# RMS-norm factor of the block outputs: column sums, root, inverse and spread replaced by a ones-matmul and in-place root and reciprocal in PSUM

A Trainium2 kernel in raw Bass, reviewed for correctness before it was run.

## The reference

~~~python
import math
import jax, jax.numpy as jnp
from jax import lax
import numpy as np
D_MODEL = 1024
BATCH = 1
SEQ = 512
DEPTH = 1
N_HEADS = 8
HEAD_DIM = 64
ATT_WIDTH = N_HEADS * HEAD_DIM
PATTERNS = ((128, 1), (512, 4), (2048, 16))
SSM_GROUPS = 16
SSM_GROUP_CH = 16
SSM_WIDTH = SSM_GROUPS * SSM_GROUP_CH
SSM_STATE = 64
D_FF = 2048
CONV_W = 3
IN_WIDTH = 3 * ATT_WIDTH + SSM_WIDTH + 2 * D_MODEL
EPS = 1e-6
NEG_INF = -1e30
def _rmsnorm(x, g):
    x32 = x.astype(jnp.float32)
    y = x32 * lax.rsqrt(jnp.mean(x32 * x32, axis=-1, keepdims=True) + EPS)
    return y.astype(x.dtype) * g
def _modulate(x, g, shift, scale):
    return _rmsnorm(x, g) * (1 + scale[:, None, :]) + shift[:, None, :]
def _alibi_slopes():
    return np.array([2.0 ** (-8.0 * (h + 1) / N_HEADS) for h in range(N_HEADS)], dtype=np.float32)
def _dilated_window_attention(q, k, v, slopes, window, dilation):
    b, s, h, hd = q.shape
    w = window // dilation
    L = s // dilation
    nb = -(-L // w)
    Lp = nb * w
    X = b * dilation
    def to_sub(t):
        t = t.reshape(b, L, dilation, h, hd).transpose(0, 2, 3, 1, 4)
        return t.reshape(X, h, L, hd)
    qs, ks, vs = to_sub(q), to_sub(k), to_sub(v)
    qb = jnp.pad(qs, ((0, 0), (0, 0), (0, Lp - L), (0, 0))).reshape(X, h, nb, w, hd)
    kp = jnp.pad(ks, ((0, 0), (0, 0), (w, Lp - L), (0, 0)))
    vp = jnp.pad(vs, ((0, 0), (0, 0), (w, Lp - L), (0, 0)))
    kb = jnp.concatenate([kp[:, :, :Lp].reshape(X, h, nb, w, hd),
                          kp[:, :, w:].reshape(X, h, nb, w, hd)], axis=3)
    vb = jnp.concatenate([vp[:, :, :Lp].reshape(X, h, nb, w, hd),
                          vp[:, :, w:].reshape(X, h, nb, w, hd)], axis=3)
    a_idx = np.arange(w)[:, None]
    j_idx = np.arange(2 * w)[None, :]
    dist = (w + a_idx - j_idx).astype(np.float32)
    kpos = np.arange(nb)[:, None, None] * w - w + j_idx[None]
    valid = (dist[None] >= 0) & (dist[None] <= w) & (kpos >= 0)
    bias = -(slopes[:, None, None] * dilation) * dist[None]
    scale = HEAD_DIM ** -0.5
    sc = jnp.einsum('xhnqd,xhnkd->xhnqk', qb, kb).astype(jnp.float32) * scale
    sc = jnp.where(valid, sc + bias[:, None], NEG_INF)
    m = jnp.max(sc, axis=-1, keepdims=True)
    p = jnp.exp(sc - m)
    den = jnp.sum(p, axis=-1, keepdims=True)
    o = jnp.einsum('xhnqk,xhnkd->xhnqd', p, vb.astype(jnp.float32)) / den
    lse = (m + jnp.log(den))[..., 0]
    o = o.reshape(X, h, Lp, hd)[:, :, :L].reshape(b, dilation, h, L, hd)
    o = o.transpose(0, 3, 1, 2, 4).reshape(b, s, h, hd)
    lse = lse.reshape(X, h, Lp)[:, :, :L].reshape(b, dilation, h, L)
    lse = lse.transpose(0, 3, 1, 2).reshape(b, s, h)
    return o, lse
def _s5_branch(u, a_re, a_im, log_dt, b_re, b_im, c_re, c_im, d_skip, w_glu, b_glu):
    f32 = jnp.float32
    bsz, s, _ = u.shape
    lr, li = a_re.astype(f32), a_im.astype(f32)
    dt = jnp.exp(log_dt.astype(f32))[:, None]
    mag = jnp.exp(lr * dt)
    ang = li * dt
    ab_re, ab_im = mag * jnp.cos(ang), mag * jnp.sin(ang)
    nr, ni = ab_re - 1.0, ab_im
    den = lr * lr + li * li
    f_re = (nr * lr + ni * li) / den
    f_im = (ni * lr - nr * li) / den
    br, bi = b_re.astype(f32), b_im.astype(f32)
    bb_re = f_re[..., None] * br - f_im[..., None] * bi
    bb_im = f_re[..., None] * bi + f_im[..., None] * br
    ug = u.astype(f32).reshape(bsz, s, SSM_GROUPS, SSM_GROUP_CH)
    bu_re = jnp.einsum('bsgc,gnc->bsgn', ug, bb_re)
    bu_im = jnp.einsum('bsgc,gnc->bsgn', ug, bb_im)
    a_re_t = jnp.broadcast_to(ab_re, bu_re.shape)
    a_im_t = jnp.broadcast_to(ab_im, bu_re.shape)
    def combine(left, right):
        ar1, ai1, xr1, xi1 = left
        ar2, ai2, xr2, xi2 = right
        return (ar2 * ar1 - ai2 * ai1,
                ar2 * ai1 + ai2 * ar1,
                ar2 * xr1 - ai2 * xi1 + xr2,
                ar2 * xi1 + ai2 * xr1 + xi2)
    _, _, xr, xi = lax.associative_scan(combine, (a_re_t, a_im_t, bu_re, bu_im), axis=1)
    y = (jnp.einsum('bsgn,gcn->bsgc', xr, c_re.astype(f32))
         - jnp.einsum('bsgn,gcn->bsgc', xi, c_im.astype(f32))
         + d_skip.astype(f32).reshape(SSM_GROUPS, SSM_GROUP_CH) * ug)
    y = y.reshape(bsz, s, SSM_WIDTH).astype(u.dtype)
    y = jax.nn.gelu(y)
    return y * jax.nn.sigmoid(y @ w_glu + b_glu)
def _hybrid_mixer(u, w_in, b_gate, a_re, a_im, log_dt, b_re, b_im, c_re, c_im,
                  d_skip, w_glu, b_glu, w_proj_att, w_proj_ssm, w_out):
    bsz, s, _ = u.shape
    proj = u @ w_in
    q, k, v, us, g_att, g_ssm = jnp.split(
        proj, [ATT_WIDTH, 2 * ATT_WIDTH, 3 * ATT_WIDTH, 3 * ATT_WIDTH + SSM_WIDTH,
               3 * ATT_WIDTH + SSM_WIDTH + D_MODEL], axis=-1)
    q = q.reshape(bsz, s, N_HEADS, HEAD_DIM)
    k = k.reshape(bsz, s, N_HEADS, HEAD_DIM)
    v = v.reshape(bsz, s, N_HEADS, HEAD_DIM)
    slopes = _alibi_slopes()
    outs, lses = [], []
    for window, dilation in PATTERNS:
        o, lse = _dilated_window_attention(q, k, v, slopes, window, dilation)
        outs.append(o)
        lses.append(lse)
    wts = jax.nn.softmax(jnp.stack(lses, axis=0), axis=0)
    o_att = jnp.sum(wts[..., None] * jnp.stack(outs, axis=0), axis=0)
    o_att = o_att.reshape(bsz, s, ATT_WIDTH).astype(u.dtype)
    y_att = o_att @ w_proj_att
    y_ssm = _s5_branch(us, a_re, a_im, log_dt, b_re, b_im, c_re, c_im,
                       d_skip, w_glu, b_glu) @ w_proj_ssm
    gb_att, gb_ssm = jnp.split(b_gate, 2, axis=-1)
    merged = jax.nn.sigmoid(g_att + gb_att) * y_att + jax.nn.sigmoid(g_ssm + gb_ssm) * y_ssm
    return merged @ w_out
def _conv_ffn(u, w_up, w_conv, b_conv, w_down):
    s = u.shape[1]
    a, val = jnp.split(u @ w_up, 2, axis=-1)
    ap = jnp.pad(a, ((0, 0), (CONV_W - 1, 0), (0, 0)))
    conv = b_conv
    for j in range(CONV_W):
        conv = conv + w_conv[j] * ap[:, CONV_W - 1 - j:CONV_W - 1 - j + s]
    return (jax.nn.silu(conv) * val) @ w_down
def first_inputs(seed: int = 0) -> dict:
    key = jax.random.key(seed)
    ks = jax.random.split(key, 32)
    f32 = jnp.float32
    L, D, G, N, C = DEPTH, D_MODEL, SSM_GROUPS, SSM_STATE, SSM_GROUP_CH
    nrm = lambda k, shape, sc: jax.random.normal(k, shape, f32) * sc
    inp = {}
    inp["x"] = nrm(ks[0], (BATCH, SEQ, D), 1.0)
    inp["c"] = nrm(ks[1], (BATCH, D), 1.0)
    inp["w_ada"] = nrm(ks[2], (L, D, 6 * D), 0.5 * D ** -0.5)
    inp["b_ada"] = nrm(ks[3], (L, 6 * D), 0.02)
    inp["g_mix"] = 1.0 + nrm(ks[4], (L, D), 0.02)
    inp["w_in"] = nrm(ks[5], (L, D, IN_WIDTH), D ** -0.5)
    inp["b_gate"] = nrm(ks[6], (L, 2 * D), 0.02)
    inp["a_re"] = -0.5 + nrm(ks[7], (L, G, N), 0.01)
    inp["a_im"] = jnp.pi * jnp.arange(N, dtype=f32)[None, None, :] + nrm(ks[8], (L, G, N), 0.01)
    inp["log_dt"] = jax.random.uniform(ks[9], (L, G), f32, math.log(1e-3), math.log(1e-1))
    inp["b_re"] = nrm(ks[10], (L, G, N, C), (2 * C) ** -0.5)
    inp["b_im"] = nrm(ks[11], (L, G, N, C), (2 * C) ** -0.5)
    inp["c_re"] = nrm(ks[12], (L, G, C, N), (2 * N) ** -0.5)
    inp["c_im"] = nrm(ks[13], (L, G, C, N), (2 * N) ** -0.5)
    inp["d_skip"] = nrm(ks[14], (L, SSM_WIDTH), 1.0)
    inp["w_glu"] = nrm(ks[15], (L, SSM_WIDTH, SSM_WIDTH), SSM_WIDTH ** -0.5)
    inp["b_glu"] = nrm(ks[16], (L, SSM_WIDTH), 0.02)
    inp["w_proj_att"] = nrm(ks[17], (L, ATT_WIDTH, D), ATT_WIDTH ** -0.5)
    inp["w_proj_ssm"] = nrm(ks[18], (L, SSM_WIDTH, D), SSM_WIDTH ** -0.5)
    inp["w_out"] = nrm(ks[19], (L, D, D), D ** -0.5)
    inp["g_ffn"] = 1.0 + nrm(ks[20], (L, D), 0.02)
    inp["w_up"] = nrm(ks[21], (L, D, 2 * D_FF), D ** -0.5)
    inp["w_conv"] = nrm(ks[22], (L, CONV_W, D_FF), CONV_W ** -0.5)
    inp["b_conv"] = nrm(ks[23], (L, D_FF), 0.02)
    inp["w_down"] = nrm(ks[24], (L, D_FF, D), D_FF ** -0.5)
    inp["g_final"] = 1.0 + nrm(ks[25], (D,), 0.02)
    return inp
def first_block(x, c, w_ada, b_ada, g_mix, w_in, b_gate, a_re, a_im, log_dt, b_re, b_im,
              c_re, c_im, d_skip, w_glu, b_glu, w_proj_att, w_proj_ssm, w_out,
              g_ffn, w_up, w_conv, b_conv, w_down, g_final):
    h = x
    c_act = jax.nn.silu(c)
    for l in range(DEPTH):
        mod = c_act @ w_ada[l] + b_ada[l]
        sh1, sc1, gt1, sh2, sc2, gt2 = jnp.split(mod, 6, axis=-1)
        u = _modulate(h, g_mix[l], sh1, sc1)
        h = h + gt1[:, None, :] * _hybrid_mixer(
            u, w_in[l], b_gate[l], a_re[l], a_im[l], log_dt[l], b_re[l], b_im[l],
            c_re[l], c_im[l], d_skip[l], w_glu[l], b_glu[l],
            w_proj_att[l], w_proj_ssm[l], w_out[l])
        u = _modulate(h, g_ffn[l], sh2, sc2)
        h = h + gt2[:, None, :] * _conv_ffn(u, w_up[l], w_conv[l], b_conv[l], w_down[l])
    return _rmsnorm(h, g_final)
DEPTH_2 = 2
MIX_WIDTH = D_MODEL
ATTN_HEADS = 8
ATTN_HEAD_DIM = 64
ATTN_DIM = ATTN_HEADS * ATTN_HEAD_DIM
CONV_DIM = D_MODEL // 4
CONV_WIDTH = 3
POOL_WINDOWS = (2, 4, 8, 16)
N_POOL_GROUPS = len(POOL_WINDOWS)
POOL_DIM = D_MODEL // 4
POOL_GD = POOL_DIM // N_POOL_GROUPS
D_FF_2 = 2816
Q_BLOCK = 128
RMS_EPS = 1e-6
SPLIT_SIZES = (ATTN_DIM, ATTN_DIM, ATTN_DIM, CONV_DIM, CONV_DIM, CONV_DIM, POOL_DIM)
IN_PROJ_WIDTH = sum(SPLIT_SIZES)
SPLIT_POINTS = tuple(int(v) for v in np.cumsum(SPLIT_SIZES)[:-1])
def _rmsnorm_2(x, g):
    x32 = x.astype(jnp.float32)
    y = x32 * lax.rsqrt(jnp.mean(x32 * x32, axis=-1, keepdims=True) + RMS_EPS)
    return (y * g.astype(jnp.float32)).astype(x.dtype)
def _swiglu(h, w_gate, w_up, w_down):
    return (jax.nn.silu(h @ w_gate) * (h @ w_up)) @ w_down
def _stick_breaking_attention(q, k, v):
    B, S, H, dh = q.shape
    nb = S // Q_BLOCK
    scale = 1.0 / math.sqrt(dh)
    kh = k.transpose(0, 2, 1, 3)
    vh = v.transpose(0, 2, 1, 3)
    q_blocks = q.transpose(0, 2, 1, 3).reshape(B, H, nb, Q_BLOCK, dh).transpose(2, 0, 1, 3, 4)
    k_pos = jnp.arange(S)
    def block(args):
        q_blk, start = args
        q_pos = start + jnp.arange(Q_BLOCK)
        z = jnp.einsum('bhqd,bhkd->bhqk', q_blk, kh).astype(jnp.float32) * scale
        mask = k_pos[None, :] < q_pos[:, None]
        log_keep = jnp.where(mask, jax.nn.log_sigmoid(-z), 0.0)
        between = lax.cumsum(log_keep, axis=3, reverse=True) - log_keep
        a = jnp.where(mask, jnp.exp(jax.nn.log_sigmoid(z) + between), 0.0)
        return jnp.einsum('bhqk,bhkd->bhqd', a.astype(vh.dtype), vh)
    out = lax.map(block, (q_blocks, jnp.arange(nb) * Q_BLOCK))
    return out.transpose(1, 0, 3, 2, 4).reshape(B, S, H * dh)
def _short_conv(gate_b, gate_c, h, conv_w):
    S = h.shape[1]
    u = gate_c * h
    u_pad = jnp.pad(u, ((0, 0), (CONV_WIDTH - 1, 0), (0, 0)))
    y = conv_w[0] * u_pad[:, 0:S] + conv_w[1] * u_pad[:, 1:S + 1] + conv_w[2] * u_pad[:, 2:S + 2]
    return gate_b * y
def _multiscale_pool(p, pool_w, pool_scale):
    B, S, C = p.shape
    p32 = p.astype(jnp.float32).reshape(B, S, N_POOL_GROUPS, POOL_GD)
    cs0 = jnp.pad(jnp.cumsum(p32, axis=1), ((0, 0), (1, 0), (0, 0), (0, 0)))
    count_base = jnp.arange(1, S + 1, dtype=jnp.float32)
    outs = []
    for gi, w in enumerate(POOL_WINDOWS):
        lagged = jnp.pad(cs0[:, :S + 1 - w, gi], ((0, 0), (w - 1, 0), (0, 0)))
        mean = (cs0[:, 1:, gi] - lagged) / jnp.minimum(count_base, w)[None, :, None]
        outs.append(mean - p32[:, :, gi])
    d = jnp.stack(outs, axis=2).astype(p.dtype)
    y = jnp.einsum('bsgc,gcd->bsgd', d, pool_w).reshape(B, S, C)
    return y * pool_scale
def _mixer(h, w_in, conv_w, pool_w, pool_scale, w_out):
    B, S, _ = h.shape
    proj = h @ w_in
    q, k, v, gate_b, gate_c, conv_h, pool_in = jnp.split(proj, SPLIT_POINTS, axis=-1)
    q = q.reshape(B, S, ATTN_HEADS, ATTN_HEAD_DIM)
    k = k.reshape(B, S, ATTN_HEADS, ATTN_HEAD_DIM)
    v = v.reshape(B, S, ATTN_HEADS, ATTN_HEAD_DIM)
    attn = _stick_breaking_attention(q, k, v)
    conv = _short_conv(gate_b, gate_c, conv_h, conv_w)
    pool = _multiscale_pool(pool_in, pool_w, pool_scale)
    return jnp.concatenate([attn, conv, pool], axis=-1) @ w_out
def second_inputs(seed: int = 0) -> dict:
    key = jax.random.key(seed)
    ks = jax.random.split(key, 11)
    f32 = jnp.float32
    x = jax.random.normal(ks[0], (BATCH, SEQ, D_MODEL), f32)
    norm_g = 1.0 + 0.05 * jax.random.normal(ks[1], (DEPTH_2, 6, D_MODEL), f32)
    ffn_w_gate = jax.random.normal(ks[2], (DEPTH_2, 2, D_MODEL, D_FF_2), f32) * D_MODEL ** -0.5
    ffn_w_up = jax.random.normal(ks[3], (DEPTH_2, 2, D_MODEL, D_FF_2), f32) * D_MODEL ** -0.5
    ffn_w_down = jax.random.normal(ks[4], (DEPTH_2, 2, D_FF_2, D_MODEL), f32) * D_FF_2 ** -0.5
    w_in = jax.random.normal(ks[5], (DEPTH_2, D_MODEL, IN_PROJ_WIDTH), f32) * D_MODEL ** -0.5
    conv_w = jax.random.normal(ks[6], (DEPTH_2, CONV_WIDTH, CONV_DIM), f32) * CONV_WIDTH ** -0.5
    pool_w = jax.random.normal(ks[7], (DEPTH_2, N_POOL_GROUPS, POOL_GD, POOL_GD), f32) * POOL_GD ** -0.5
    pool_scale = 1.0 + 0.05 * jax.random.normal(ks[8], (DEPTH_2, POOL_DIM), f32)
    w_out = jax.random.normal(ks[9], (DEPTH_2, MIX_WIDTH, D_MODEL), f32) * MIX_WIDTH ** -0.5
    return {"x": x, "norm_g": norm_g, "ffn_w_gate": ffn_w_gate, "ffn_w_up": ffn_w_up,
            "ffn_w_down": ffn_w_down, "w_in": w_in, "conv_w": conv_w, "pool_w": pool_w,
            "pool_scale": pool_scale, "w_out": w_out}
def second_block(x, norm_g, ffn_w_gate, ffn_w_up, ffn_w_down, w_in, conv_w, pool_w, pool_scale, w_out):
    for l in range(DEPTH_2):
        g = norm_g[l]
        f = _swiglu(_rmsnorm_2(x, g[0]), ffn_w_gate[l, 0], ffn_w_up[l, 0], ffn_w_down[l, 0])
        x = x + 0.5 * _rmsnorm_2(f, g[1])
        m = _mixer(_rmsnorm_2(x, g[2]), w_in[l], conv_w[l], pool_w[l], pool_scale[l], w_out[l])
        x = x + _rmsnorm_2(m, g[3])
        f = _swiglu(_rmsnorm_2(x, g[4]), ffn_w_gate[l, 1], ffn_w_up[l, 1], ffn_w_down[l, 1])
        x = x + 0.5 * _rmsnorm_2(f, g[5])
    return x
def setup_inputs(seed=0):
    out = dict(first_inputs(seed))
    for name, value in second_inputs(seed + 1).items():
        if name != "x":
            out[name + "_2"] = value
    return out
def reference(
    x, c, w_ada, b_ada, g_mix, w_in, b_gate, a_re, a_im, log_dt, b_re, b_im, c_re, c_im, d_skip,
    w_glu, b_glu, w_proj_att, w_proj_ssm, w_out, g_ffn, w_up, w_conv, b_conv, w_down, g_final,
    norm_g_2, ffn_w_gate_2, ffn_w_up_2, ffn_w_down_2, w_in_2, conv_w_2, pool_w_2, pool_scale_2,
    w_out_2,
):
    x = first_block(
        x, c, w_ada, b_ada, g_mix, w_in, b_gate, a_re, a_im, log_dt, b_re, b_im, c_re, c_im,
        d_skip, w_glu, b_glu, w_proj_att, w_proj_ssm, w_out, g_ffn, w_up, w_conv, b_conv,
        w_down, g_final,
    )
    return second_block(
        x, norm_g_2, ffn_w_gate_2, ffn_w_up_2, ffn_w_down_2, w_in_2, conv_w_2, pool_w_2,
        pool_scale_2, w_out_2,
    )
_drawn_inputs = setup_inputs
def setup_inputs(seed=0):
    import zlib
    import numpy as np
    out = dict(_drawn_inputs(seed))
    spreads = {}
    factors = {'g_mix': 8.0,
     'b_gate': 8.0,
     'a_re': 64.0,
     'a_im': 60.408,
     'log_dt': 64.0,
     'b_re': 64.0,
     'b_im': 64.0,
     'c_re': 64.0,
     'c_im': 64.0,
     'b_glu': 8.0,
     'g_ffn': 6.137,
     'b_conv': 8.0}
    for name, (base, spread) in spreads.items():
        noise = np.random.default_rng([zlib.crc32(name.encode()), seed]).standard_normal(out[name].shape)
        drawn = base * np.exp(spread * noise) if base else spread * noise
        out[name] = __import__('jax').numpy.asarray(drawn.astype(out[name].dtype))
    for name, factor in factors.items():
        out[name] = (out[name] * factor).astype(out[name].dtype)
    return out
~~~

## The kernel before

This version passed the check below.

Parts that the change does not touch are left out, as marked.

~~~python
from collections import namedtuple
from contextlib import ExitStack
import concourse.bass as bass
from concourse import mybir
F32 = mybir.dt.float32
F32R = mybir.dt.float32r
ALU = mybir.AluOpType
ACT = mybir.ActivationFunctionType
P = 128
T = 512
D = 1024
DC = D // P
EPS = 1e-6
HEADS, HD = 8, 64
HEAD_PAIRS = HEADS // 2
TB = T // P
ATT_SCALE = HD ** -0.5
LAYERS = 2
SSM_TILES = 8
SSM_CH = 16
STRIDE = 4
CHUNKS = T // STRIDE
HALF1 = 8
HALF2 = 11
RING = HALF2 * P
# ... lines 26 to 29 left out
FIRST_OF_NORM = 1
# ... lines 31 to 34 left out
PAIRS_PER_LAYER = 2 * FFN2_PAIRS + MIX2_PAIRS
COLS = {}
# ... lines 37 to 44 left out
N_COLS = _at
TABS = {}
# ... lines 47 to 51 left out
N_TABS = _at
MASKS = TABS["dist"][0]
CONV_STEPS = 2
POOL_SUMS, PE_SUMS = (0, 3, 5), (1, 2, 4, 6)
NORMS = 3 * LAYERS + 1
TWO_PI_1, TWO_PI_2, TWO_PI_3 = 6.28125, 0.0019350051879882812, 3.0199159819567e-07
INV_TWO_PI = 0.15915494309189535
ROUND_MAGIC = 12582912.0
PI_SAFE, HALF_PI = 3.1415925, 1.5707963267948966
# ... lines 61 to 72 left out
def program(nc, d):
    ctx = ExitStack()
    with ctx:
        def sb(name, shape, dt=F32):
            return ctx.enter_context(nc.sbuf_tensor(name, shape, dt))
        def sem(name):
            return ctx.enter_context(nc.semaphore(name))
# ... lines 80 to 166 left out
        banks = [ctx.enter_context(nc.psum_tensor(n, [P, T], F32)) for n in
# ... lines 168 to 173 left out
        halves = (slice(0, T // 2), slice(T // 2, T))
        half_bank, half_rows = (unit_bank[1], unit_bank[0]), (stat_bank, mix[0])
        sum_bank = (mix[1], *score, unit_bank[0])
        root_last = out_bank[:, TB:2 * TB]
        carry = stat_bank
        x_ux = mix
        group_bank = (*unit_bank, score[1])
# ... lines 181 to 188 left out
        zeroed = sem("zeroed")
        raw_loaded = [sem(f"raw_loaded{i}") for i in range(2)]
        first_loaded = [sem(f"first_loaded{i}") for i in range(2)]
        first_hi_ready, first_lo_ready = sem("first_hi_ready"), sem("first_lo_ready")
        half_done, half_taken, half_squared = (sem(n) for n in ("half_done", "half_taken", "half_squared"))
        half_summed, half_root, half_inverse, half_spread = (
            sem(n) for n in ("half_summed", "half_root", "half_inverse", "half_spread"))
        t_ready, x_joined, x_copied = sem("t_ready"), sem("x_joined"), sem("x_copied")
        first_done, first_taken = sem("first_done"), sem("first_taken")
        u_full = sem("u_full")
        x1_sums, x1_root, x1_inverse, x1_spread = (
            sem(n) for n in ("x1_sums", "x1_root", "x1_inverse", "x1_spread"))
        sums_ready, cross_ready, cross_sums, grown_ready, root_ready, inverse_ready, spread_ready, rstd_ready = (
            sem(n) for n in ("sums_ready", "cross_ready", "cross_sums", "grown_ready", "root_ready",
                             "inverse_ready", "spread_ready", "rstd_ready"))
        hi_ready = sem("hi_ready")
        lo_ready = sem("lo_ready")
        unit_done = sem("unit_done")
        taken = [sem(f"taken{i}") for i in range(2)]
        cact_ready = sem("cact_ready")
        ada_used = sem("ada_used")
        row_ready, mod_turned = sem("row_ready"), sem("mod_turned")
        ada_added = sem("ada_added")
        x_squared, x_added = sem("x_squared"), sem("x_added")
        mod_ready = sem("mod_ready")
        prep_ready = sem("prep_ready")
        sq_ready = sem("sq_ready")
        sq_used = sem("sq_used")
        fsq_ready = sem("fsq_ready")
        fsq_added = sem("fsq_added")
        ux_ready = sem("ux_ready")
        uhi_ready = sem("uhi_ready")
        u_ready = sem("u_ready")
        x_ready = sem("x_ready")
        conv_ready = sem("conv_ready")
        silu_ready = sem("silu_ready")
        hidden_ready = sem("hidden_ready")
        hhi_ready = sem("hhi_ready")
        h_ready = sem("h_ready")
        ssm_act, ssm_vec = sem("ssm_act"), sem("ssm_vec")
        B_padded, B_turned, B_ready = sem("B_padded"), sem("B_turned"), sem("B_ready")
        bu_done, bu_ready = sem("bu_done"), sem("bu_ready")
        C_ready, k_done, k_taken, within_loaded = (
            sem(n) for n in ("C_ready", "k_done", "k_taken", "within_loaded"))
        us_chunked, y_taken, y_loaded = sem("us_chunked"), sem("y_taken"), sem("y_loaded")
        scan_ready = sem("scan_ready")
        y_done, y_ready, gelu_ready, glu_done, glu_ready, yy_ready, yhi_ready, y_split = (
            sem(n) for n in ("y_done", "y_ready", "gelu_ready", "glu_done", "glu_ready", "yy_ready",
                             "yhi_ready", "y_split"))
        v_turned, v_ready = sem("v_turned"), sem("v_ready")
        s_done, s_biased, p_ready, p_weighted, p_scaled, p_turned, pT_ready, pv_done = (
            sem(n) for n in ("s_done", "s_biased", "p_ready", "p_weighted", "p_scaled", "p_turned",
                             "pT_ready", "pv_done"))
        ohi_ready, o_taken = sem("ohi_ready"), sem("o_taken")
        sig_ready, ym_done, merged_ready, mhi_ready, m_ready = (
            sem(n) for n in ("sig_ready", "ym_done", "merged_ready", "mhi_ready", "m_ready"))
        v2_turned, v2_ready = sem("v2_turned"), sem("v2_ready")
        qk_turned = sem("qk_turned")
        z_done, softp_ready, kept_ready, kept_summed, log_a_ready, log_a_turned, a_ready = (
            sem(n) for n in ("z_done", "softp_ready", "kept_ready", "kept_summed", "log_a_ready", "log_a_turned",
                             "a_ready"))
# ... lines 250 to 257 left out
        def col(name, i=0, n=1):
            return cols[:, bass.ds(COLS[name][0] + i, n)]
        def tab(name, a=0, b=None):
            at, n = TABS[name]
            return tabs[:, at + a:at + (n if b is None else b)]
# ... lines 263 to 277 left out
        CONSTS = 16
        LAST_PAIR = LAYER0 + LAYERS * PAIRS_PER_LAYER
# ... lines 280 to 517 left out
        def _(e):
            def unit(p, s, hi, lo, ks, bank=None, first=0, before=None, signal=True, free=1):
                bank = unit_bank[s] if bank is None else bank
                if signal is True or signal == "first":
# ... lines 522 to 542 left out
            EIGHT = range(DC)
# ... lines 544 to 549 left out
            def group_high(s, c):
                e.matmul(group_bank[s][:], group_weights(s)[0][:, c * P:(c + 1) * P], u_hi[:, c, :], start=c == 0,
                         stop=False)
            def group_rest(s, c, last=False):
                mm = e.matmul(group_bank[s][:], group_weights(s)[0][:, c * P:(c + 1) * P], u_lo[:, c, :], start=False,
                              stop=last)
                if last:
                    mm.then_inc(unit_done, 1)
            def group_low(s, c, last=False):
                mm = e.matmul(group_bank[s][:], group_weights(s)[1][:, c * P:(c + 1) * P], u_hi[:, c, :], start=False,
                              stop=last)
                if last:
                    mm.then_inc(unit_done, 1)
            def keep_warm(n, bank=mix[1]):
                for _ in range(n):
                    e.matmul(bank[:, 0:P], tab("ident"), tab("ident"), start=True, stop=True)
            def token_sums(sums, src, first=True, last=True):
                for b in range(TB):
                    mm = e.matmul(sums[:, b:b + 1], src[:, b * P:(b + 1) * P], tab("ones", 0, 1),
                                  start=first and b == 0, stop=last and b == TB - 1)
                return mm
            def spread(n, inv, bank):
                e.wait_ge(inverse_ready, n)
                for b in range(TB):
                    mm = e.matmul(bank[:, b * P:(b + 1) * P], inv[:, b:b + 1].broadcast_to([P, P]), tab("ident"),
                                  start=True, stop=True)
                mm.then_inc(spread_ready, 1)
            def first_units(q, at=None, insert=None):
                def low(c):
# ... lines 579 to 596 left out
            def last_unit(r, p, n_k):
                def half_products(hf, inserts):
# ... lines 599 to 604 left out
                    for k in range(n_k):
                        if k in inserts:
                            inserts[k]()
                        wh, wl = w_hi[:, 1, k * P:(k + 1) * P], w_lo[:, 1, k * P:(k + 1) * P]
                        e.matmul(bank[:, cs], wh, h_hi[:, k, cs], start=k == 0, stop=False)
                        e.matmul(bank[:, cs], wh, h_lo[:, k, cs], start=False, stop=False)
                        mm = e.matmul(bank[:, cs], wl, h_hi[:, k, cs], start=False, stop=k == n_k - 1)
                    mm.then_inc(half_done, 1)
                def sums(hf, src, first):
                    for b in (2 * hf, 2 * hf + 1):
                        mm = e.matmul(square_sum[:, b:b + 1], src[:, b * P:(b + 1) * P], tab("ones", 0, 1),
                                      start=first and b == 2 * hf, stop=not first and b == 2 * hf + 1)
                    return mm
                def sums_of_rest(hf):
                    e.wait_ge(fsq_added, (DC - 1) * (r + 1))
                    sums(hf, f_acc, True)
                def sums_of_last(hf):
                    e.wait_ge(half_squared, hf + 1)
                    sums(hf, gf_sq, False).then_inc(half_summed, 1)
                def first_sums():
                    sums_of_rest(0)
                    sums_of_last(0)
                def half_factor(hf):
                    e.wait_ge(half_inverse, hf + 1)
                    for b in (2 * hf, 2 * hf + 1):
                        mm = e.matmul(half_rows[hf][:, b * P:(b + 1) * P], inv_f[:, b:b + 1].broadcast_to([P, P]),
                                      tab("ident"), start=True, stop=True)
                    mm.then_inc(half_spread, 1)
                def add_x(n):
                    e.matmul(sum_bank[n][:, halves[1]], tab("ident"), x[:, PE_SUMS[n], halves[1]], start=True, stop=False)
                half_products(0, {})
                half_products(1, {3: first_sums, 8: lambda: half_factor(0)})
                sums_of_rest(1)
                for n in range(3):
                    add_x(n)
                sums_of_last(1)
                half_factor(1)
                add_x(3)
                for n, c in enumerate(PE_SUMS):
                    e.wait_ge(t_ready, n + 1)
                    e.matmul(sum_bank[n][:, halves[1]], tab("ident"), f[:, c, halves[1]], start=False,
                             stop=True).then_inc(x_joined, 1)
            def norm(r):
                e.wait_ge(fsq_added, (DC - 1) * (r + 1))
                token_sums(square_sum, f_acc, last=False)
                keep_warm(3)
                e.wait_ge(fsq_ready, 2 * DC * r + 2 * (DC - 1) + 1)
                token_sums(square_sum, f_sq, first=False).then_inc(sums_ready, 1)
                keep_warm(3)
                spread(2 * r + 1, inv_f, stat_bank)
                e.wait_ge(cross_ready, r + 1)
                mm = token_sums(gf_sum, gf_acc)
                if r:
                    mm = token_sums(cross_sum, cross_acc)
                mm.then_inc(cross_sums, 1)
                keep_warm(4)
                first_units(FIRST_OF_NORM + r, 6, lambda: spread(2 * r + 2, inv_u, mix[1]))
            def u_chunk(m):
                return lambda c: e.wait_ge(u_ready, DC * (2 + m) + c + 1)
            def h_chunk(h0):
                return lambda c: e.wait_ge(h_ready, h0 + c + 1)
            def down(p0, h0, n_k, pairs=DC // 2):
                with e.Fori(0, pairs) as i:
                    unit(p0 + i, 0, from_h, from_h_lo, range(n_k), before=h_chunk(h0))
                    unit(p0 + i, 1, from_h, from_h_lo, range(n_k))
            def turn_v(free, free_at, src_sem, src_at, done):
                e.wait_ge(free, free_at)
                e.wait_ge(src_sem, src_at)
                for i in range(TB):
                    mm = e.transpose(out_bank[:, i * P:(i + 1) * P], vT_st[:, i * P:(i + 1) * P], tab("ident"))
                mm.then_inc(done, 1)
            def mixer2(l):
                pm = mix2(l)
                def values(j):
                    J = HEAD_PAIRS * l + j
                    e.wait_ge(v2_ready, J + 1)
                    e.wait_ge(a_ready, 8 * J + 2 * TB)
                    for i in range(TB):
                        for h in range(2):
                            rows = slice(HD * h, HD * h + HD)
# ... lines 685 to 687 left out
                def head_pair(j):
                    J = HEAD_PAIRS * l + j
                    def z(h):
# ... lines 691 to 694 left out
                        for b in range(TB):
# ... lines 696 to 700 left out
                            e.matmul(z_bank[b][:, 0:(b + 1) * P], q[rows, b * P:(b + 1) * P], k[rows, 0:(b + 1) * P],
                                     start=True, stop=True).then_inc(z_done, 1)
                    def turn_logs(h):
                        for b in range(TB):
# ... lines 705 to 726 left out
                for m in range(2):
                    e.wait_ge(pool_in, 2 * l + m + 1)
                    e.matmul(score[m][:], pool_w[:, m, :], pooled[:, m, :], start=True, stop=True).then_inc(pool_done, 1)
                def cat_chunk(c):
                    if c < HEAD_PAIRS:
# ... lines 732 to 782 left out
            for s in range(2):
                e.wait_ge(hi_ready, s + 1)
                e.wait_ge(taken[s], 1)
            def both(product, c, ready=None, last=False):
                if ready is not None:
                    e.wait_ge(ready, c + 1)
# ... lines 789 to 861 left out
            def scores(j, n):
# ... lines 863 to 869 left out
                e.matmul(score[h][:, 0:(b + 1) * P], q_st[rows, b * P:(b + 1) * P],
                         k_st[rows, 0:(b + 1) * P], start=True, stop=True).then_inc(s_done, 1)
            def turn_probs(j, n):
                b, h = divmod(n, 2)
# ... lines 874 to 946 left out
            e.wait_ge(sq_ready, DC)
            token_sums(square_sum, sq[:, 1, :], first=False).then_inc(x1_sums, 1)
            keep_warm(1)
            turn_ada(2, score[1], TB)
# ... lines 951 to 993 left out
        def _(e):
# ... lines 995 to 1007 left out
            def token_root(out, src):
                e.activation(out, src, ACT.Sqrt, bias=eps[:], scale=1.0 / D).then_inc(root_ready, 1)
            def f_squares(p, s, part, c, g):
                e.wait_ge(taken[s], p + 2)
                settled()
                fc = part[:, bass.ds(c, 1), :].rearrange("p a t -> p (a t)")
                e.activation(f_sq, fc, ACT.Square).then_inc(fsq_ready, 1)
                if g is not None:
                    e.activation(gf_sq, fc, ACT.Square, scale=g(c)).then_inc(fsq_ready, 1)
            def first_high(q, s):
                e.wait_ge(first_loaded[s], 16 * (q + 1))
                e.activation(first_hi[:, s, :], first_raw[:, s, :], ACT.Copy).then_inc(first_hi_ready, 1)
            def norm(r, p, part, g):
                ahead = r < NORMS - 1
                g = g if ahead else None
                def pair(i):
                    for s in range(2):
                        refill(p + i + 1, s, D if r in (2, 5) or r == 0 else RING)
                        f_squares(p + i, s, part, 2 * i + s, g)
                with e.Fori(0, DC // 2 - 2) as i:
                    pair(i)
                if ahead:
                    first_high(FIRST_OF_NORM + r, 0)
                pair(DC // 2 - 2)
                p = p + DC // 2 - 1
                if ahead:
                    first_high(FIRST_OF_NORM + r, 1)
                    refill(p + 1, 0)
                f_squares(p, 0, part, DC - 2, g)
                if not ahead:
                    for hf, cs in enumerate(halves):
                        e.wait_ge(half_taken, hf + 1)
                        e.activation(gf_sq[:, cs], part[:, DC - 1, cs], ACT.Square).then_inc(half_squared, 1)
                        at = slice(2 * hf, 2 * hf + 2)
                        e.wait_ge(half_summed, hf + 1)
                        e.activation(root_last[:, at], square_sum[:, at], ACT.Sqrt, bias=eps[:],
                                     scale=1.0 / D).then_inc(half_root, 1)
                    for n, c in enumerate(PE_SUMS):
                        e.wait_ge(x_joined, n + 1)
                        e.activation(x[:, c, halves[1]], sum_bank[n][:, halves[1]], ACT.Copy).then_inc(x_copied, 1)
                    return
                f_squares(p, 1, part, DC - 1, g)
                e.wait_ge(sums_ready, r + 1)
                token_root(root_f, square_sum)
                for c in range(DC):
                    e.wait_ge(x_ready, DC * r + c + 1)
                    gain = col("norm_g", 2 * r * DC + c)
                    e.activation(u_hi[:, c, :], x[:, c, :], ACT.Identity, scale=gain).then_inc(uhi_ready, 1)
                    e.activation(u_all[:, c, :], x[:, c, :], ACT.Identity, scale=gain).then_inc(u_full, 1)
                    if c == 3:
                        e.wait_ge(grown_ready, r + 1)
                        token_root(root_u, x_sum)
                refill(p + 1, 1)
                e.wait_ge(spread_ready, 2 * r + 2)
                e.activation(rstd[:], mix[1][:], ACT.Copy).then_inc(rstd_ready, 1)
            def post_gain(r):
                table, at = (cols, COLS["norm_g"][0]) if r % 3 == 2 else (half_g, 0)
                return lambda c: table[:, bass.ds(at + (2 * r - 1) * DC + c, 1)]
            def shifted(half, c):
                e.wait_ge(mod_ready, half + 1)
                e.wait_ge(ux_ready, c + 1)
                e.activation(u_hi[:, c, :], x_ux[c % 2][:], ACT.Identity, bias=mod[:, c:c + 1]).then_inc(uhi_ready, 1)
            e.wait_ge(cols_loaded, 16)
            e.activation(c_act[:], col("c", 0, 8), ACT.Silu).then_inc(cact_ready, 1)
            e.activation(co[:, 0, :], col("log_dt", 0, 8), ACT.Exp).then_inc(ssm_act, 1)
            e.wait_ge(ssm_vec, 1)
            e.activation(co[:, 3, :], co[:, 1, :], ACT.Exp)
            e.activation(co[:, 7, :], co[:, 5, :], ACT.Sin)
            e.activation(co[:, 8, :], co[:, 6, :], ACT.Sin).then_inc(ssm_act, 1)
            e.wait_ge(x_loaded, 16)
            e.wait_ge(prep_ready, 1)
            for c in range(DC):
                e.activation(x_sq[:, c, :], x[:, c, :], ACT.Square).then_inc(x_squared, 1)
            def take_row(used, m, row):
                e.wait_ge(ada_used, used)
                e.activation(ada_row[m], row, ACT.Copy).then_inc(row_ready, 1)
            e.wait_ge(x0_sums, 1)
            e.activation(root_x, score[1][:, 0:TB], ACT.Sqrt, bias=eps[:], scale=1.0 / D).then_inc(x0_root, 1)
            take_row(DC, 0, out_bank[:, 0:2 * P])
            for s in range(2):
                refill(IN1, s)
                shifted(0, s)
            e.wait_ge(third_loaded, 16)
            e.activation(third_hi[:], third_raw[:], ACT.Copy).then_inc(hi_ready, 1)
# ... lines 1092 to 1101 left out
            def stage_q(bank):
                e.activation(q_st, bank[:], ACT.Copy, scale=-ATT_SCALE).then_inc(taken[0], 1)
            refill(in_pair(0, 1), 0)
            stage_q(group_bank[2])
# ... lines 1106 to 1108 left out
            def gate(s, g):
                settled()
                e.activation(gates[:, bass.ds(g, 1), :].rearrange("p a t -> p (a t)"), unit_bank[s][:],
                             ACT.Identity, bias=col("b_gate", g)).then_inc(taken[s], 1)
            def take_out(j):
                e.wait_ge(pv_done, j + 1)
                e.activation(h_hi[:, 7 + j, :], out_bank[:], ACT.Copy).then_inc(ohi_ready, 1)
            def heads(j):
                def exps(n):
                    b, h = divmod(n, 2)
                    W = (b + 1) * P
                    e.wait_ge(s_biased, 8 * j + n + 1)
                    e.activation(nsc[:, h, 0:W], nsc[:, h, 0:W], ACT.Exp, bias=stat[:, n:n + 1],
                                 scale=-1.0).then_inc(p_ready, 1)
                def divide(n):
                    b, h = divmod(n, 2)
                    W = (b + 1) * P
                    e.wait_ge(p_weighted, 8 * j + n + 1)
                    e.activation(nsc[:, h, 0:W], nsc[:, h, 0:W], ACT.Identity,
                                 scale=stat[:, 16 + n:17 + n]).then_inc(p_scaled, 1)
                last = j == HEAD_PAIRS - 1
                refill(in_pair(j, 1), 1)
# ... lines 1131 to 1139 left out
                for n, (p, s) in enumerate(((2, 1), (3, 0), (3, 1), (4, 0))):
# ... lines 1141 to 1146 left out
                    if j == 1 and n in (1, 2):
                        e.wait_ge(k_done, n)
                        e.activation(K_small[0:32, 4 * n - 4:4 * n, :].rearrange("p i n -> p (i n)"),
                                     stat_bank[0:32, :], ACT.Copy).then_inc(k_taken, 1)
                    if last and n in (1, 2):
                        e.wait_ge(y_done, n)
# ... lines 1153 to 1168 left out
            for m in range(2):
                e.wait_ge(glu_done, m + 1)
                e.activation(glu_s[:, m, :], score[m][:], ACT.Sigmoid, bias=col("b_glu", m)).then_inc(glu_ready, 1)
            for m in range(2):
                e.wait_ge(yy_ready, m + 1)
# ... lines 1174 to 1207 left out
            e.wait_ge(x1_sums, 1)
            e.activation(root_f, square_sum, ACT.Sqrt, bias=eps[:], scale=1.0 / D).then_inc(x1_root, 1)
            e.wait_ge(mod_ready, 3)
            for c in range(DC):
                e.wait_ge(ux_ready, DC + c + 1)
                shift = mod[:, 24 + c:25 + c]
                e.activation(u_hi[:, c, :], ux[:, c % 2, :], ACT.Identity, bias=shift).then_inc(uhi_ready, 1)
                e.activation(u1[:, c, :], ux[:, c % 2, :], ACT.Identity, bias=shift).then_inc(u_full, 1)
            refill(FFN1 + 1, 1)
            e.preload_act_table_set("silu_and_others")
            for half in range(2):
                p0 = FFN1 + half * FFN1_HALF
                def hidden1(i, first=False):
                    banks = score if first else unit_bank
                    if not first:
# ... lines 1223 to 1249 left out
            for l in range(LAYERS):
                for s_ffn in range(2):
                    e.preload_act_table_set("silu_and_others")
                    r = 3 * l + 2 * s_ffn + 1
                    for half in range(2):
                        p0 = ffn2(l, s_ffn, half)
                        h0 = 16 + 44 * l + 22 * s_ffn + HALF2 * half
                        def hidden(i, n, ahead=True):
                            if ahead:
                                refill(p0 + i + 1, 0, n)
# ... lines 1260 to 1292 left out
                    for j in range(HEAD_PAIRS):
                        J = HEAD_PAIRS * l + j
                        def size(h, b):
                            W = (b + 1) * P
                            e.wait_ge(z_done, 8 * J + TB * h + b + 1)
                            e.activation(softp[:, b, 0:W], z_bank[b][:, 0:W], ACT.Abs).then_inc(act_step, 1)
                        def shrunk(h, b, step):
                            az = softp[:, b, 0:(b + 1) * P]
                            e.wait_ge(act_step, 8 * (2 * J + h) + step)
                            e.activation(az, az, ACT.Exp, scale=-1.0).then_inc(act_step, 1)
                        def log(h, b, step):
                            az = softp[:, b, 0:(b + 1) * P]
                            e.wait_ge(act_step, 8 * (2 * J + h) + step)
                            e.activation(az, az, ACT.Ln, bias=1.0).then_inc(softp_ready, 1)
                        def logs(h):
                            size(h, 0)
# ... lines 1309 to 1341 left out
                    for m in range(2):
                        e.wait_ge(pool_done, 2 * l + m + 1)
                        settled()
                        e.activation(h_hi[:, 6 + m, :], score[m][:], ACT.Identity,
                                     scale=col("pool_scale", 2 * l + m)).then_inc(phi_ready, 1)
                    refill(pm + MIX2_IN, 1)
                    e.preload_act_table_set("sqrt_and_others")
                    norm(3 * l + 2, pm + MIX2_IN, f, post_gain(3 * l + 2))
        @block.vector
        def _(e):
# ... lines 1352 to 1419 left out
            e.wait_ge(x0_root, 1)
            e.reciprocal(inv_x, root_x).then_inc(x0_inverse, 1)
            def lr_at(n):
                return lam[:, 0, :, n]
# ... lines 1424 to 1464 left out
            def take_reduced(m, bank, at, n):
                e.wait_ge(mod_turned, m + 1)
                step(e.tensor_tensor(mod[:, at:at + n], bank[:, 0:n], col("b_ada", at, n), ALU.add))
            def amplify(n, g_name, scale):
                step(e.scalar_tensor_tensor(amp[:, 8 * n:8 * n + 8], mod[:, scale:scale + 8], 1.0,
                                            col(g_name, 0, 8), ALU.add, ALU.mult))
# ... lines 1471 to 1561 left out
            def split_out(j):
                e.wait_ge(ohi_ready, j + 1)
                e.tensor_tensor(h_lo[:, j, :], out_bank[:], as32(h_hi[:, 7 + j, :]), ALU.subtract).then_inc(o_taken, 1)
            def bias(j):
                for h in range(2):
                    step(e.tensor_scalar(bias_h[h], tab("dist"), col("slopes", 2 * j + h), None, ALU.mult))
            def heads(j):
                def score_bias(n):
                    b, h = divmod(n, 2)
                    W = (b + 1) * P
# ... lines 1572 to 1575 left out
                def weigh(n):
                    b, h = divmod(n, 2)
                    W = (b + 1) * P
                    e.wait_ge(p_ready, 8 * j + n + 1)
                    step(e.tensor_tensor_reduce(nsc[:, h, 0:W], nsc[:, h, 0:W], tab("count", T - W, T),
                                                1.0, 0.0, ALU.mult, ALU.add, stat[:, 8 + n:9 + n]))
                    e.reciprocal(stat[:, 16 + n:17 + n], stat[:, 8 + n:9 + n]).then_inc(p_weighted, 1)
                def take_probs(n):
                    b, h = divmod(n, 2)
# ... lines 1585 to 1647 left out
            for i in range(DC // 2):
                for s in range(2):
# ... lines 1650 to 1656 left out
                    e.wait_ge(taken[s], p + 2)
                    e.tensor_tensor(out_bank[:], stat_bank[:], slot(25), ALU.add).then_inc(merged_ready, 1)
                    add_ada(c, 32, 0, ada_gate[:, c % 4, :], mix, gate_sum)
                    e.wait_ge(mhi_ready, c + 1)
# ... lines 1661 to 1681 left out
            e.wait_ge(x1_root, 1)
            e.reciprocal(inv_f, root_f).then_inc(x1_inverse, 1)
            take_turned(4, 24, score[1])
            amplify(1, "g_ffn", 32)
# ... lines 1686 to 1698 left out
            for half in range(2):
                p0 = FFN1 + half * FFN1_HALF
                def hidden1(i, first=False):
                    c = HALF1 * half + i
                    if first:
# ... lines 1704 to 1737 left out
            def last_halves(g):
# ... lines 1739 to 1743 left out
                def inverse(hf):
                    at = slice(2 * hf, 2 * hf + 2)
                    e.wait_ge(half_root, hf + 1)
                    e.reciprocal(inv_f[:, at], root_last[:, at]).then_inc(half_inverse, 1)
                def scale(hf, c, out, done):
                    cs = halves[hf]
                    e.scalar_tensor_tensor(out, f[:, c, cs], g(c), half_rows[hf][:, cs], ALU.mult,
# ... lines 1751 to 1761 left out
                for c in range(DC - 1):
                    scale(1, c, f[:, c, halves[1]], f_scaled if c in POOL_SUMS else t_ready)
                c, cs = DC - 1, halves[1]
                step(e.scalar_tensor_tensor(unit_bank[1][:, cs], f[:, c, cs], g(c), half_rows[1][:, cs], ALU.mult,
                                            ALU.mult))
                e.tensor_tensor(x[:, c, cs], unit_bank[1][:, cs], x[:, c, cs], ALU.add).then_inc(x_ready, 1)
            def norm(r, p, take, part, g, update):
# ... lines 1769 to 1779 left out
                    e.wait_ge(fsq_ready, 2 * (DC * r + c) + 2)
                    step(e.tensor_tensor(out, gf_run, gf_sq, ALU.add))
                def add_cross(p, s, c, out):
                    e.wait_ge(taken[s], p + 2)
                    settled()
                    step(e.scalar_tensor_tensor(cross, row(x, c), g(c), row(f, c), ALU.mult, ALU.mult))
                    step(e.tensor_tensor(out, cross_run, cross, ALU.add))
                def chunk(p, s, c, ahead_of_last=0):
                    e.wait_ge(unit_done, 2 * p + s + 1)
                    take(p, s, c)
                    if crossed:
                        add_cross(p, s, c, cross_acc if ahead_of_last == 1 else cross_run)
                    if ahead_of_last == 1:
                        return
                    e.wait_ge(fsq_ready, 2 * DC * r + (2 if ahead else 1) * c + 1)
                    step(e.tensor_tensor(f_acc if ahead_of_last == 2 else f_run, f_run, f_sq, ALU.add))
                    if ahead:
                        add_gf(c, gf_run)
                    e.sem_inc(fsq_added, 1)
                with e.Fori(0, DC // 2 - 1) as i:
                    turn = step.enter(i, 2 * ((2 if crossed else 0) + 1 + ahead))
                    for s in range(2):
                        chunk(p + i, s, 2 * i + s)
                step.at = turn + (DC // 2 - 1) * 2 * ((2 if crossed else 0) + 1 + ahead)
                p = p + DC // 2 - 1
                chunk(p, 0, DC - 2, 2)
                if not ahead:
                    last_halves(g)
                    return
                chunk(p, 1, DC - 1, 1)
                e.wait_ge(root_ready, 2 * r + 1)
                e.reciprocal(inv_f, root_f).then_inc(inverse_ready, 1)
                add_gf(DC - 1, gf_acc)
                e.sem_inc(cross_ready, 1)
                e.wait_ge(spread_ready, 2 * r + 1)
                for c in range(DC):
                    update(c)
                    if c == 3:
                        e.wait_ge(cross_sums, r + 1)
                        step(e.tensor_tensor(scaled, gf_sum, inv_f, ALU.mult))
                        if r:
                            step(e.scalar_tensor_tensor(grown, cross_sum, 2.0, scaled, ALU.mult, ALU.add))
                            step(e.tensor_tensor(grown, grown, inv_f, ALU.mult))
                            e.wait_ge(grown_ready, r)
                            e.tensor_tensor(x_sum, x_sum, grown, ALU.add).then_inc(grown_ready, 1)
                        else:
                            e.tensor_tensor(x_sum, scaled, inv_f, ALU.mult).then_inc(grown_ready, 1)
                    if c == 5:
                        e.wait_ge(root_ready, 2 * r + 2)
                        e.reciprocal(inv_u, root_u).then_inc(inverse_ready, 1)
                e.wait_ge(u_ready, DC * (2 + r) + DC - 2)
                for c in range(DC - 2, DC):
                    e.wait_ge(u_full, DC * (1 + r) + c + 1)
                    e.tensor_tensor(u_lo[:, c, :], u_all[:, c, :], as32(u_hi[:, c, :]),
                                    ALU.subtract).then_inc(u_ready, 1)
                e.wait_ge(rstd_ready, r + 1)
            def take_x(p, s, c):
                xc = flat(x[:, bass.ds(c, 1), :])
                e.scalar_tensor_tensor(xc, unit_bank[s][:], mod[:, bass.ds(40 + c, 1)], xc, ALU.mult,
                                       ALU.add).then_inc(taken[s], 1)
            def take_f(p, s, c):
                fc = flat(f[:, bass.ds(c, 1), :])
                e.tensor_tensor(fc, unit_bank[s][:], fc, ALU.add).then_inc(taken[s], 1)
            def take_new(p, s, c):
                settled()
                e.tensor_copy(flat(f[:, bass.ds(c, 1), :]), unit_bank[s][:]).then_inc(taken[s], 1)
            def final_norm(c):
                e.scalar_tensor_tensor(x[:, c, :], x[:, c, :], col("g_final", c), stat_bank[:], ALU.mult,
                                       ALU.mult).then_inc(x_ready, 1)
            def post_gain(r):
                table, at = (cols, COLS["norm_g"][0]) if r % 3 == 2 else (half_g, 0)
                return lambda c: table[:, bass.ds(at + (2 * r - 1) * DC + c, 1)]
            def post_norm(g):
                def update(c):
                    step(e.scalar_tensor_tensor(unit_bank[c % 2][:], f[:, c, :], g(c), stat_bank[:], ALU.mult,
                                                ALU.mult))
                    e.tensor_tensor(x[:, c, :], unit_bank[c % 2][:], x[:, c, :], ALU.add).then_inc(x_ready, 1)
                return update
            norm(0, p0 + HALF1, take_x, x, lambda c: col("g_final", c), final_norm)
            for l in range(LAYERS):
# ... lines 1860 to 1864 left out
                for s_ffn in range(2):
                    r = 3 * l + 2 * s_ffn + 1
                    for half in range(2):
                        p0 = ffn2(l, s_ffn, half)
                        h0 = 16 + 44 * l + 22 * s_ffn + HALF2 * half
                        def hidden(i, first=False):
                            p, banks = p0 + i, score if first else unit_bank
                            done, at = (first_done, 2 * (FIRST_OF_NORM + r - 1)) if first else (unit_done, 2 * p)
# ... lines 1873 to 1897 left out
                    A, B = padded[:, 0, :], padded[:, 1, :]
                    Z = 16
# ... lines 1900 to 1933 left out
                    def head_pair(j):
                        J = HEAD_PAIRS * l + j
# ... lines 1936 to 2016 left out
def _tiles(w):
    K, F = w.shape
# ... lines 2019 to 2090 left out
def kernel(**inputs):
# ... lines 2092 to 2096 left out
    d = {k: nc.dram_tensor(f"in_{k}", v.shape, F32, kind="ExternalInput").ap() for k, v in arrays.items()}
    d["out"] = nc.dram_tensor("out", (DC, P, T), F32, kind="ExternalOutput").ap()
# ... lines 2099 to 2102 left out
~~~

## The change

The change shortens the critical path of each inner norm. An all-ones stationary matrix makes TensorE put every token's sum of squares on all 128 partitions of `stat_bank`; ScalarE then takes the root in place and VectorE the reciprocal in place. This removes the trip through per-token columns and the spreading matmuls before the residual update. The column form (`square_sum`, `root_f`, `inv_f`) stays for the running sum of squares of `x`, and its reciprocal moves behind the first update. A new semaphore `rows_root` hands the rooted rows to VectorE, and the counts of `sums_ready` and `spread_ready` are adjusted.

~~~diff
--- before.py
+++ after.py
@@ -215,8 +215,9 @@
         sq_ready = sem("sq_ready")
         sq_used = sem("sq_used")
         fsq_ready = sem("fsq_ready")
         fsq_added = sem("fsq_added")
+        rows_root = sem("rows_root")
         ux_ready = sem("ux_ready")
         uhi_ready = sem("uhi_ready")
         u_ready = sem("u_ready")
         x_ready = sem("x_ready")
@@ -646,13 +647,13 @@
                              stop=True).then_inc(x_joined, 1)
             def norm(r):
                 e.wait_ge(fsq_added, (DC - 1) * (r + 1))
                 token_sums(square_sum, f_acc, last=False)
-                keep_warm(3)
+                e.matmul(stat_bank[:], tab("ones"), f_acc, start=True, stop=False)
+                keep_warm(1)
                 e.wait_ge(fsq_ready, 2 * DC * r + 2 * (DC - 1) + 1)
+                e.matmul(stat_bank[:], tab("ones"), f_sq, start=False, stop=True).then_inc(sums_ready, 1)
                 token_sums(square_sum, f_sq, first=False).then_inc(sums_ready, 1)
-                keep_warm(3)
-                spread(2 * r + 1, inv_f, stat_bank)
                 e.wait_ge(cross_ready, r + 1)
                 mm = token_sums(gf_sum, gf_acc)
                 if r:
                     mm = token_sums(cross_sum, cross_acc)
@@ -1046,9 +1047,11 @@
                         e.wait_ge(x_joined, n + 1)
                         e.activation(x[:, c, halves[1]], sum_bank[n][:, halves[1]], ACT.Copy).then_inc(x_copied, 1)
                     return
                 f_squares(p, 1, part, DC - 1, g)
-                e.wait_ge(sums_ready, r + 1)
+                e.wait_ge(sums_ready, 2 * r + 1)
+                e.activation(stat_bank[:], stat_bank[:], ACT.Sqrt, bias=eps[:], scale=1.0 / D).then_inc(rows_root, 1)
+                e.wait_ge(sums_ready, 2 * r + 2)
                 token_root(root_f, square_sum)
                 for c in range(DC):
                     e.wait_ge(x_ready, DC * r + c + 1)
                     gain = col("norm_g", 2 * r * DC + c)
@@ -1057,9 +1060,9 @@
                     if c == 3:
                         e.wait_ge(grown_ready, r + 1)
                         token_root(root_u, x_sum)
                 refill(p + 1, 1)
-                e.wait_ge(spread_ready, 2 * r + 2)
+                e.wait_ge(spread_ready, r + 1)
                 e.activation(rstd[:], mix[1][:], ACT.Copy).then_inc(rstd_ready, 1)
             def post_gain(r):
                 table, at = (cols, COLS["norm_g"][0]) if r % 3 == 2 else (half_g, 0)
                 return lambda c: table[:, bass.ds(at + (2 * r - 1) * DC + c, 1)]
@@ -1806,15 +1809,17 @@
                 if not ahead:
                     last_halves(g)
                     return
                 chunk(p, 1, DC - 1, 1)
-                e.wait_ge(root_ready, 2 * r + 1)
-                e.reciprocal(inv_f, root_f).then_inc(inverse_ready, 1)
                 add_gf(DC - 1, gf_acc)
                 e.sem_inc(cross_ready, 1)
-                e.wait_ge(spread_ready, 2 * r + 1)
+                e.wait_ge(rows_root, r + 1)
+                step(e.reciprocal(stat_bank[:], stat_bank[:]))
                 for c in range(DC):
                     update(c)
+                    if c == 0:
+                        e.wait_ge(root_ready, 2 * r + 1)
+                        e.reciprocal(inv_f, root_f).then_inc(inverse_ready, 1)
                     if c == 3:
                         e.wait_ge(cross_sums, r + 1)
                         step(e.tensor_tensor(scaled, gf_sum, inv_f, ALU.mult))
                         if r:
~~~

## The check

The check is the build for the chip, then a run in the instruction-level simulator with its race detector on. The run must end, and the outputs must be finite and agree with the reference within bounds. The ways it can end:

A. it passes
B. a data race: two accesses to the same memory (SBUF, PSUM or DRAM) that nothing orders, a PSUM bank conflict among them
C. a semaphore race: a wait that different increments can meet, or an increment or clear that is not ordered with a wait and can change what the wait sees
D. deadlock or hang: instructions wait on each other for ever, whether the build finds the cycle, the simulator stops, or the run times out
E. NaN or inf turns up in an output or on the way
F. wrong values: finite, but they differ from the reference by more than the check allows
G. a read of memory that was never written or still holds another tile's data, or an access out of bounds
H. the build refuses the kernel: no space, an operand or instruction that the hardware rules do not allow, or a check of the builder such as low-precision accumulation
I. the chip stops the program with an error

## The review, before the run

**Counts over r = 0..5 (r = 6 takes the `last_unit` path)**
- `sums_ready` now rises twice per norm, both times from TensorE in program order. ScalarE waits for `2 * r + 1`, then `2 * r + 2`. Safe.
- `spread_ready` rises once per norm, from the inserted `spread(2 * r + 2, inv_u, mix[1])`. ScalarE waits for `r + 1`. Safe in the code shown.
- `inverse_ready` still rises twice (`inv_f`, `inv_u`), and the remaining spread waits for `2 * r + 2`. `root_ready` still rises twice. `rows_root` rises once and is awaited at `r + 1`. Safe.
- No cycle was found. The row sums need only `fsq_added` and `fsq_ready`. `cross_ready` precedes the wait on `rows_root`, and `token_root(root_f, ...)` needs nothing from the updates.

**`stat_bank`**
- TensorE now writes it earlier, after `fsq_added` reaches `(DC - 1) * (r + 1)`. VectorE's reads in the previous norm precede that increment, through stepped updates or, for r = 0, through the `x_ready` to `u_full` chain.
- The accumulation opens with `start=True` and closes with `stop=True`. The `keep_warm` between them writes `mix[1]`, another bank.
- TensorE to ScalarE is ordered by `sums_ready`, ScalarE to VectorE by `rows_root`. The in-place reciprocal is inside `step`, so updates read finished data.

**`f_acc`, `f_sq`**
- The new reads precede the first `sums_ready` increment, which ScalarE awaits before going on. The next writes under these names are a norm later. Safe.

**Shapes and numerics**
- The output is 128 x 512 fp32, one bank. `tab("ones")` must be 128 columns wide; its definition is not shown, but `tab("ones", 0, 1)` elsewhere shows it is wider than one.
- The formula is still 1/sqrt(sum/D + eps). Sqrt was already in use here.

**`inv_f` on VectorE: least trust**
- Before, `e.reciprocal(inv_f, root_f)` was followed by `add_gf`, which contains a `step`, and by a wait on `spread_ready`, which TensorE raised only after `inverse_ready`. Either one ordered the write before `step(e.tensor_tensor(scaled, gf_sum, inv_f, ALU.mult))`.
- Now the reciprocal sits after `update(0)`, without a `step`. For r >= 1, `post_norm` supplies a `step` in `update(1)`, a later instruction on the same engine, which covers it.
- For r = 0 the update is `final_norm`, which has no `step` and only raises `x_ready`. VectorE runs the reciprocal, then `final_norm` for c = 1, 2, 3, then `e.wait_ge(cross_sums, 1)`, then reads `inv_f`.
- `cross_sums` comes from TensorE, which waited only for `cross_ready`, and that was raised before the reciprocal. No semaphore path runs from the `inv_f` write to its read.
- The Trainium skill's VectorE page says the pipeline drain does not make a same-engine read-after-write safe. It also reports that one intervening op removed the stale read on silicon. A detector that follows only semaphores would still report it. The kernel steps its other dependent VectorE pairs or waits on a semaphore for them, which suggests that the detector insists.

**`square_sum` against `gf_sum`: a second lost ordering**
- Before, TensorE could not start `token_sums(gf_sum, gf_acc)` until VectorE had used `root_f`, because it waited for `inverse_ready` and `cross_ready`. ScalarE's read of `square_sum` was therefore over.
- Now `e.sem_inc(cross_ready, 1)` precedes the `root_ready` wait. ScalarE has a 512-column Sqrt to do before `token_root(root_f, square_sum)`, so TensorE can be writing `gf_sum` during that read.
- `last_unit` occupies the other banks, which leaves `square_sum` in `out_bank` or `mix[0]`; `root_last = out_bank[:, TB:2 * TB]` hints at `out_bank[:, 0:TB]`. If `gf_sum` or `cross_sum` shares the bank, this is a PSUM bank conflict. The definitions are omitted, so nothing shown closes this.

Chances: A 27%, B 62%, C 2%, D 2%, E 1%, F 2%, G 1%, H 2%, I 1%.

Forecast: B

## The result

The version failed with a data race.

~~~text
RaceCondition: Single-core race (core 0)
READ(arena) without proper synchronization with prior op WRITE(arena) which is DVE instruction #665, but this READ is only synchronized with DVE instructions through #663.
Prior Instruction I-12222 : DVE Reciprocal wait:S[root_ready]>=1 out=[dt.float32@arena_set+5764:[[13312, 128], [1, 4]]] in=[dt.float32@arena_set+5760:[[13312, 128], [1, 4]]]  update:S[inverse_ready]++1
Current Instruction I-12227 : DVE TensorTensor wait:S[cross_sums]>=1 out=[dt.float32@arena_set+5772:[[13312, 128], [1, 4]]] in=[dt.float32@mix0_set:[[512, 128], [1, 4]], dt.float32@arena_set+5764:[[13312, 128], [1, 4]]] op=AluOpType.mult  update:S[vec_step]++1
~~~

## The repair

A later version passed the same check. Against the failing version:

~~~diff
--- before.py
+++ after.py
@@ -1814,18 +1814,19 @@
                 e.sem_inc(cross_ready, 1)
                 e.wait_ge(rows_root, r + 1)
                 step(e.reciprocal(stat_bank[:], stat_bank[:]))
                 for c in range(DC):
                     update(c)
                     if c == 0:
                         e.wait_ge(root_ready, 2 * r + 1)
                         e.reciprocal(inv_f, root_f).then_inc(inverse_ready, 1)
                     if c == 3:
+                        e.wait_ge(inverse_ready, 2 * r + 1)
                         e.wait_ge(cross_sums, r + 1)
                         step(e.tensor_tensor(scaled, gf_sum, inv_f, ALU.mult))
                         if r:
                             step(e.scalar_tensor_tensor(grown, cross_sum, 2.0, scaled, ALU.mult, ALU.add))
                             step(e.tensor_tensor(grown, grown, inv_f, ALU.mult))
                             e.wait_ge(grown_ready, r)
                             e.tensor_tensor(x_sum, x_sum, grown, ALU.add).then_inc(grown_ready, 1)
                         else:
                             e.tensor_tensor(x_sum, scaled, inv_f, ALU.mult).then_inc(grown_ready, 1)
~~~

## Why

The fault lies in where the change put one reciprocal and what it removed around it. Before, VectorE ran `e.reciprocal(inv_f, root_f).then_inc(inverse_ready, 1)`, then `add_gf`, which contains a `step`. It then waited with `e.wait_ge(spread_ready, 2 * r + 1)`. TensorE raised that count only after its own wait on `inverse_ready`, so the write of `inv_f` was proven finished before any update.

The change deleted that spread and its wait, and moved the reciprocal to `if c == 0:` after `update(0)`. The increment of `inverse_ready` stayed, but VectorE did not wait for it. The reader is unchanged: `step(e.tensor_tensor(scaled, gf_sum, inv_f, ALU.mult))` at `c == 3`, behind `e.wait_ge(cross_sums, r + 1)`.

The message gives the trip. The Reciprocal waits for `S[root_ready]>=1`, and 2 * r + 1 = 1 gives r = 0. The TensorTensor waits for `S[cross_sums]>=1`, and r + 1 = 1 gives r = 0 again. The reciprocal writes four columns at arena offset 5764, and the TensorTensor reads the same four columns.

At r = 0 `update` is `final_norm`, which has no `step`; it only raises `x_ready`. VectorE's order in the code is the stepped `stat_bank` reciprocal, `final_norm(0)`, the `inv_f` reciprocal, `final_norm` for c = 1, 2 and 3, and then the read.

The message says the read is synchronized through DVE #663, while the write is #665. That fits #663 being the stepped `stat_bank` reciprocal and #664 being `final_norm(0)`. The body of `step` is left out, so this matching is an inference.

The wait on `cross_sums` cannot help. TensorE raises it after waiting for `cross_ready`, and VectorE raises `cross_ready` before it issues the `inv_f` reciprocal. Program order on one engine did not satisfy the detector.

For r >= 1 `update` comes from `post_norm`, whose `update(1)` contains a `step` on an instruction issued after the reciprocal. That should cover the write there. The only report is at r = 0, and nothing shown tests the later norms of that version.

The repair is one line: `e.wait_ge(inverse_ready, 2 * r + 1)` in front of the read. Each norm from r = 0 to r = 5 raises `inverse_ready` twice, first for `inv_f` and then for `inv_u` at `c == 5`. At the start of norm r the count is 2 * r, so 2 * r + 1 can only mean that this `inv_f` reciprocal has completed.

The awaited instruction precedes the wait on the same engine, so no cycle arises. This is a cure: the increment is attached to the writing instruction, and the reader now waits for it. It serves every r, including those that `post_norm` covered already.

The ones-matmuls into `stat_bank`, the in-place Sqrt, `rows_root`, and the new counts of `sums_ready` and `spread_ready` are not what the report names. They stand unchanged in the version that passed.

The change also lets TensorE start `token_sums(gf_sum, gf_acc)` before ScalarE has read `square_sum`. The message places `gf_sum` in `mix0_set`. The repair does not touch that ordering and passes, so the check found no conflict there. The bank of `square_sum` is not shown.

## On a chip

Probably no harm as the code stands. Three `final_norm` instructions lie between the write and the read, and the Trainium skill's VectorE page reports that one intervening VectorE op removed the stale read it had measured. That is an observation, not a guarantee; the same page says the pipeline drain does not make a same-engine read-after-write safe, and no chip run is shown.

## The review in hindsight

The review named the fault and the letter. The deciding step was to ask, for the moved reciprocal, which semaphore path still joined the write of `inv_f` to its read, separately for each kind of `update`. It found that `post_norm` brings a `step` and `final_norm` does not, so r = 0 was bare. It also saw that `cross_sums` descends from a `cross_ready` raised before the reciprocal. The message confirms both the instruction pair and the trip.

Its second suspicion, that `square_sum` and `gf_sum` might collide in one bank, was not reported, and the repaired version passes without touching it. The review left that open because the definitions are omitted, which was fair. It rightly did not count the instructions between write and read as an ordering, even after citing the measurement that one such op removes the stale read.

## What to carry to other kernels

When a change deletes a wait or moves an instruction past one, list every later read that the wait ordered, including reads on the engine that made the write. A round trip through another engine may have been the only proof that a same-engine write had finished. Where a loop body is passed in as a function, trace each variant: here one supplied a `step` and the other did not. If the write already raises a semaphore, check whether a wait for its exact count just before the read closes the gap, and whether any other increment could meet that count.
